# A change to a kernel

A Trainium2 kernel in raw Bass. Each change is traced through the code before it is run; then its result is given, and at the end why.

## The inputs

From the reference program:

~~~python
D_MODEL = 1024
BATCH = 1
SEQ = 512
DEPTH = 2
ATT_HEADS = 8
ATT_HEAD_DIM = 64
ATT_WIDTH = ATT_HEADS * ATT_HEAD_DIM
DILATED_PATTERNS = ((128, 1), (512, 4), (2048, 16))
ATT_BLOCK = 128
ROPE_THETA = 500000.0
ROPE_DIM = ATT_HEAD_DIM // 4
MLSTM_HEADS = 4
MLSTM_HEAD_DIM = 128
MLSTM_WIDTH = MLSTM_HEADS * MLSTM_HEAD_DIM
MLSTM_CHUNK = 64
CONV_WIDTH = 4
FORGET_BIAS = 3.0
D_FF = 4 * D_MODEL
NORM_EPS = 1e-6
COL_AQ = 0
COL_AK = COL_AQ + ATT_WIDTH
COL_AV = COL_AK + ATT_WIDTH
COL_MQ = COL_AV + ATT_WIDTH
COL_MK = COL_MQ + MLSTM_WIDTH
COL_MV = COL_MK + MLSTM_WIDTH
COL_MO = COL_MV + MLSTM_WIDTH
COL_MI = COL_MO + MLSTM_WIDTH
COL_MF = COL_MI + MLSTM_HEADS
COL_GA = COL_MF + MLSTM_HEADS
COL_GB = COL_GA + D_MODEL
D_IN = COL_GB + D_MODEL
DEPTH_2 = 1
SSD_HEADS = 16
SSD_HEAD_DIM = 64
SSD_INNER = SSD_HEADS * SSD_HEAD_DIM
SSD_GROUPS = 2
SSD_STATE = 128
SSD_CONV_DIM = SSD_INNER + 2 * SSD_GROUPS * SSD_STATE
SSD_CHUNK = 128
ATT_KV_HEADS = 2
IDX_HEADS = 4
def setup_inputs(seed=0):
    out = dict(first_inputs(seed))
    for name, value in second_inputs(seed + 1).items():
        if name != "x":
            out[name + "_2"] = value
    return out
def setup_inputs(seed=0):
    import zlib
    import numpy as np
    out = dict(_drawn_inputs(seed))
    spreads = {}
    factors = {'conv_b': 3.061}
    for name, (base, spread) in spreads.items():
        noise = np.random.default_rng([zlib.crc32(name.encode()), seed]).standard_normal(out[name].shape)
        drawn = base * np.exp(spread * noise) if base else spread * noise
        out[name] = jnp.asarray(drawn.astype(out[name].dtype))
    for name, factor in factors.items():
        out[name] = (out[name] * factor).astype(out[name].dtype)
    return out
~~~

## The kernel

This version passes the check below. Parts that the changes do not touch are left out, as marked.

~~~python
import math
from contextlib import ExitStack
import numpy as np
import concourse.bass as bass
from concourse import mybir
F32 = mybir.dt.float32
F32R = mybir.dt.float32r
I32 = mybir.dt.int32
ACT = mybir.ActivationFunctionType
ALU = mybir.AluOpType
AX = mybir.AxisListType
P = 128
T = 512
TT = T // P
D = 1024
KD = D // P
# ... lines 17 to 19 left out
SLOT = 2048
UC = SLOT // KD
UT = UC // P
ARENA = 25728
HEADS, HD = 8, 64
# ... lines 25 to 80 left out
    side, begin, budget = None, 0, 0
    def __init__(self, k, name, prev):
        self.k, self.name, self.prev, self.ends = k, name, prev, []
        self.base = dict(k.tallies.get(name, {}))
    def beside(self, side, begin, budget):
        self.side, self.begin, self.budget = side, begin, budget
# ... lines 87 to 95 left out
    def sem(self, name):
        key = f"{self.name}_{name}"
        if key not in self.k.named:
            self.k.named[key] = self.k.new_sem(key)
        return self.k.named[key]
    def at(self, name, n):
        return self.sem(name), n + self.base.get(name, 0)
# ... lines 103 to 116 left out
class Kern:
# ... lines 118 to 122 left out
    def at(self, name, off, cols, dt=F32, parts=P):
        assert off + cols <= self.arena_words, (name, off, cols)
        key = name, off, cols, dt, parts
        if key not in self.tiles:
            same = sum(1 for known in self.tiles if known[0] == name)
            self.tiles[key] = self.nc.alloc_sbuf_tensor_at(f"{name}_{same}" if same else name, [parts, cols], dt,
                                                           offset=self.arena + 4 * off)
        return self.tiles[key]
# ... lines 131 to 144 left out
    def hh(self, i):
        return self.hhi[:, i * T:(i + 1) * T]
    def hl(self, i):
        return self.hlo[:, i * T:(i + 1) * T]
    def stream_sems(self):
        self.landed = [self.new_sem(f"unit_landed_{i}") for i in range(2)]
        self.hi_done = self.new_sem("unit_hi_done")
        self.split = self.new_sem("unit_split")
        self.unit_used = self.new_sem("unit_used")
        self.units = 0
CHUNKS = SLOT // T
def wait_split(k, pe, u0, du=0, part=CHUNKS):
    pe.wait_ge(k.split, du * CHUNKS + (u0 * CHUNKS + part))
def parts(i, cols):
    return ((i + 1) * cols - 1) // T + 1
def units(k, n):
    k.units += n
    return k.units - n
def load_unit(k, sp, u0, du, src, cols):
    slot = k.slot(u0)
    if not (isinstance(du, int) and u0 + du < 2):
        sp.wait_ge(k.split, du * CHUNKS + (u0 - 1) * CHUNKS)
    n = src.shape[1]
    dst = k.wraw[:, slot * SLOT:slot * SLOT + n * cols].rearrange("p (k n) -> p k n", n=cols)
    sp.dma_start(dst, src).then_inc(k.landed[slot], 16)
def hi_unit(k, act, u0, du):
    slot = k.slot(u0)
    act.wait_ge(k.landed[slot], du * 8 + 16 * (u0 // 2 + 1))
    if not (isinstance(du, int) and u0 + du < 2):
# ... lines 174 to 183 stand in the diff
            .then_inc(k.split, 1)
    def one(slot, value):
        pool.wait_ge(k.hi_done, value)
        for a in range(slot * SLOT, (slot + 1) * SLOT, T):
            chunk(a)
    for c in range(CHUNKS):
        pool.wait_ge(k.hi_done, c + 1)
        chunk(c * T)
    one(1, 2 * CHUNKS)
    with pool.Fori(1, n // 2) as i:
        one(0, i * (2 * CHUNKS) + CHUNKS)
        one(1, i * (2 * CHUNKS) + 2 * CHUNKS)
    if n % 2:
        one(0, n * CHUNKS)
def fm_unit(k, pe, u0, kt, cols, xh, xl, outs, ready=None, done=None, between=None):
    a = k.slot(u0) * SLOT
    if ready:
        for i in range(kt):
            w = [slice(a + i * cols + c * P, a + i * cols + (c + 1) * P) for c in range(len(outs))]
            pe.wait_ge(*ready.at("hi", i + 1))
            for c, out in enumerate(outs):
                pe.matmul(out, k.whi[:, w[c]], xh(i), start=i == 0, stop=False, skip_group_check=True)
                pe.matmul(out, k.wlo[:, w[c]], xh(i), start=False, stop=False, skip_group_check=True)
            pe.wait_ge(*ready.at("lo", i + 1))
            for c, out in enumerate(outs):
                mm = pe.matmul(out, k.whi[:, w[c]], xl(i), start=False, stop=i == kt - 1, skip_group_check=True)
# ... lines 210 to 212 left out
    for c, out in enumerate(outs):
        for i in range(kt):
            w = slice(a + i * cols + c * P, a + i * cols + (c + 1) * P)
            pe.matmul(out, k.whi[:, w], xh(i), start=i == 0, stop=False)
            pe.matmul(out, k.whi[:, w], xl(i), start=False, stop=False)
# ... lines 218 to 223 left out
def fm_lead(k, pe, u, kt, cols, hand, outs, done):
    a = k.slot(u) * SLOT
    for i in range(kt):
# ... lines 227 to 229 left out
        for c, out in enumerate(outs):
            w = slice(a + i * cols + c * P, a + i * cols + (c + 1) * P)
            pe.matmul(out, k.whi[:, w], k.hh(i), start=i == 0, stop=False, skip_group_check=True)
            pe.matmul(out, k.wlo[:, w], k.hh(i), start=False, stop=False, skip_group_check=True)
    for c, out in enumerate(outs):
        for i in range(kt):
            w = slice(a + i * cols + c * P, a + i * cols + (c + 1) * P)
            if c == 0:
                pe.wait_ge(*hand.at("lo", i + 1))
            mm = pe.matmul(out, k.whi[:, w], k.hl(i), start=False, stop=i == kt - 1, skip_group_check=True)
# ... lines 240 to 242 left out
class Hand(Stage):
    ACC, SUMS, RSTD = 5, 6, 7
    def __init__(self, k, prev, tile, w, at, rstd, seed=KD - 1):
# ... lines 246 to 256 left out
    def x(self, t):
        return self.k.xT[:, t * T:(t + 1) * T]
    def hi(self, act, t):
        act.wait_ge(*self.tile(t))
        act.activation(self.k.hh(t), self.x(t), ACT.Copy, scale=self.w(t)).then_inc(self.sem("hi"), 1)
    def lo(self, dve, t):
        dve.wait_ge(*self.at("hi", t + 1))
        dve.scalar_tensor_tensor(self.k.hl(t), self.x(t), self.w(t), self.k.hh(t), ALU.mult, ALU.subtract)\
# ... lines 265 to 270 left out
        t, ps = self.order[n], self.k.ps[:, self.ACC, :]
# ... lines 272 to 299 left out
    def act(self, act):
# ... lines 301 to 305 left out
        act.activation(k.root[:, 0:TT], k.ps[:, self.SUMS, 0:TT], ACT.Sqrt, bias=k.eps[:, 0:1],
                       scale=1.0 / D).then_inc(self.sem("root"), 1)
# ... lines 308 to 310 left out
        act.activation(self.rstd, k.ps[:, self.RSTD, :], ACT.Copy).then_inc(self.sem("rstd"), 1)
    def diagonals(self, act, diag, cols, name):
        for i in range(TT):
            act.activation(diag[:, i * P:(i + 1) * P], self.k.const(C_ID), ACT.Copy, scale=cols[:, i:i + 1])\
# ... lines 315 to 319 left out
class TwoNorms(Hand):
# ... lines 321 to 330 left out
        t, ps = self.order[n], self.k.ps[:, self.ACC2, :]
# ... lines 332 to 356 left out
    def act(self, act):
# ... lines 358 to 362 left out
        act.activation(k.root[:, 0:TT], k.ps[:, self.SUMS, 0:TT], ACT.Sqrt, bias=k.eps[:, 0:1],
                       scale=1.0 / D).then_inc(self.sem("root"), 1)
        act.wait_ge(*self.at("first", 3))
        act.activation(self.root2, self.m2, ACT.Sqrt, bias=k.eps[:, 0:1], scale=1.0 / D)\
# ... lines 367 to 371 left out
        act.activation(self.rstd, k.ps[:, self.RSTD, :], ACT.Copy).then_inc(self.sem("rstd"), 1)
# ... lines 373 to 387 left out
        self.hand = hand
# ... lines 389 to 396 left out
class LastNorm(Hand):
# ... lines 398 to 404 left out
    def tile_act(self, act, t):
# ... lines 406 to 410 left out
        act.activation(self.x(t), self.x(t), ACT.Copy, scale=self.w(t)).then_inc(self.sem("hi"), 1)
    def tile_dve(self, dve, t):
        if t >= 2:
            self.add(dve, t - 1)
    def last_dve(self, dve):
        self.add(dve, KD - 1)
    def add(self, dve, t):
        dve.wait_ge(*self.at("squared", t + 1))
        if t > 1:
            dve.wait_ge(*self.at("added", t - 1))
        dve.tensor_tensor(self.acc, self.acc, self.sq[(t - 1) % self.SLOTS], ALU.add).then_inc(self.sem("added"), 1)
    def act(self, act):
        k = self.k
        act.activation(k.eps[:, 4:5], k.eps[:, 0:1], ACT.Sqrt)
        act.wait_ge(*self.at("sums", 1))
        act.activation(k.root[:, 0:TT], k.ps[:, self.SUMS, 0:TT], ACT.Sqrt, bias=k.eps[:, 0:1],
                       scale=1.0 / D).then_inc(self.sem("root"), 1)
class Job:
    def __init__(self, who, evac, c=None, tm=None, need=(), rows=P, post=None, move=None):
        self.who, self.evac, self.c, self.tm, self.need, self.rows, self.post = who, evac, c, tm, need, rows, post
        self.move, self.us = move, None
class Jobs(Stage):
    PIECE, LATER = 6, 4
    def __init__(self, k, name, prev, hand, before):
        super().__init__(k, name, prev)
        self.units, self.jobs, self.pieces = [], [], []
# ... lines 437 to 443 stand in the diff
        n = {f"bank{b}": (len(self.jobs) + 3 - b) // 4 for b in range(4)}
        return {**n, "job": self.early, "post": self.posts}
    def unit(self, src, kt, cols, xh, xl, jobs):
        u = units(self.k, 1)
        lead = not self.units
        short = not lead and self.words < SLOT
        self.words = kt * cols
        self.units.append((u, src, cols))
        for job in jobs:
            job.n, job.u, job.kt, job.cols, job.xh, job.xl = len(self.jobs), u, kt, cols, xh, xl
# ... lines 454 to 459 stand in the diff
            if job.post:
                self.posts += 1
            job.posts = self.posts
            if job.move:
                self.moves[len(self.units) - 1 + self.LATER] = job
            self.jobs.append(job)
            if lead:
                if job.last:
                    self.pieces.append(jobs)
                job.end = 1
                continue
            if job.c is not None:
                steps = [(job, None, i) for i in range(kt)]
                per = self.PIECE // 3
            else:
                steps = [(job, t, i) for t in range(job.tm[0], job.tm[1]) for i in range(kt)]
                per = self.PIECE * 2 // 3
            for a in range(0, len(steps), per):
                self.pieces.append(steps[a:a + per])
            job.end = len(self.pieces)
        return len(self.pieces)
    def wide(self, srcs, xh, xl, jobs):
        us = [units(self.k, 1) for _ in srcs]
        short = self.words < SLOT
        self.words = SLOT
        self.units += [(u, src, T) for u, src in zip(us, srcs)]
        for job in jobs:
# ... lines 487 to 491 left out
            self.jobs.append(job)
        half, per = KD // 2, self.PIECE // 3
        for n in range(2):
            for job in jobs:
                for a in range(n * half, (n + 1) * half, per):
                    self.pieces.append([(job, job.tm[0], i) for i in range(a, a + per)])
                job.end = len(self.pieces)
            if n == 0:
                self.marks.append((len(self.pieces), us[0]))
        return len(self.pieces)
    def wide_pe(self, pe, job, t, i):
# ... lines 503 to 505 left out
        a = k.slot(u) * SLOT + r * T
# ... lines 507 to 512 left out
        tok, w, out = slice(t * P, (t + 1) * P), slice(a, a + T), k.ps[:, b, :]
        pe.matmul(out, job.xh(i)[:, tok], k.whi[:, w], start=i == 0, stop=False, skip_group_check=True)
        pe.matmul(out, job.xl(i)[:, tok], k.whi[:, w], start=False, stop=False, skip_group_check=True)
        mm = pe.matmul(out, job.xh(i)[:, tok], k.wlo[:, w], start=False, stop=i == KD - 1, skip_group_check=True)
        if i == KD - 1:
            mm.then_inc(k.unit_used if job.last else self.sem("job"), 1)
# ... lines 519 to 528 left out
    def sp(self, sp):
        for n, (u, src, cols) in enumerate(self.units):
            if u:
                load_unit(self.k, sp, u, 0, src, cols)
            if n in self.moves:
                sp.wait_ge(*self.posted(self.moves[n]))
                self.moves[n].move(sp)
# ... lines 536 to 544 left out
    def lead_pe(self, pe, jobs):
        k = self.k
        for job in jobs:
            for s, v in job.need:
                pe.wait_ge(s, v)
        fm_lead(k, pe, jobs[0].u, jobs[0].kt, jobs[0].cols, self.hand, [k.ps[:, job.n, :] for job in jobs],
                [k.unit_used if job.last else self.sem("job") for job in jobs])
# ... lines 552 to 565 left out
    def step_pe(self, pe, job, t, i):
        k = self.k
        b, a = job.n % 4, k.slot(job.u) * SLOT + i * job.cols
        t0 = 0 if t is None else job.tm[0]
        if job.chunked and t in (None, t0) and i and parts(i, job.cols) > parts(i - 1, job.cols):
            wait_split(k, pe, job.u, part=parts(i, job.cols))
        if i == 0 and t in (None, t0):
# ... lines 573 to 575 left out
            for s, v in job.need:
                pe.wait_ge(s, v)
        if t is None:
            w = slice(a + job.c * P, a + job.c * P + job.rows)
            out, ops = k.ps[0:job.rows, b, :], [(k.whi[:, w], job.xh(i)), (k.whi[:, w], job.xl(i)),
# ... lines 581 to 583 left out
        else:
            _, t1, off, width, pitch = job.tm
            w = slice(a + off, a + off + width)
            tok = slice(t * P, (t + 1) * P)
            out = k.ps[:, b, (t - t0) * pitch:(t - t0) * pitch + width]
            ops = [(job.xh(i)[:, tok], k.whi[:, w]), (job.xl(i)[:, tok], k.whi[:, w]),
# ... lines 590 to 595 left out
            mm.then_inc(k.unit_used if job.last else self.sem("job"), 1)
# ... lines 597 to 619 left out
    def __init__(self, k, name, prev, jobs, upto=None, ends=None):
# ... lines 621 to 629 left out
class Rope(Stage):
    UNITS = 4
    def __init__(self, k, name, prev, qk, swapped):
        super().__init__(k, name, prev)
        self.qk, self.swapped = qk, swapped
        self.ends = [self.at("turned", self.UNITS)]
    def tally(self):
        return {"swapped": 64 * self.UNITS, "cos": self.UNITS, "sin": self.UNITS, "turned": self.UNITS}
    def move(self, j):
        half, w = ROPE_DIM // 2, slice(2 * j * T, (2 * j + 2) * T)
# ... lines 640 to 648 left out
    def dve(self, dve):
        k = self.k
        self.join(dve)
        both = lambda x: x.unsqueeze(1).broadcast_to([P, 2, T])
        for j in range(self.UNITS):
            self.side_out("dve", dve, 3 * j, 3 * self.UNITS)
            scale = -HD ** -0.5 if j < self.UNITS // 2 else 1.0
            w = slice(2 * j * T, (2 * j + 2) * T)
# ... lines 657 to 659 left out
            dve.scalar_tensor_tensor(tiles, tiles, scale, both(k.cos[:, :]), ALU.mult, ALU.mult)\
               .then_inc(self.sem("cos"), 1)
            self.side_out("dve", dve, 3 * j + 1, 3 * self.UNITS)
            dve.scalar_tensor_tensor(swapped, swapped, scale, both(k.sin[:, :]), ALU.mult, ALU.mult)\
# ... lines 664 to 667 left out
            dve.tensor_tensor(tiles, tiles, swapped, ALU.add).then_inc(self.sem("turned"), 1)
# ... lines 669 to 671 left out
class Attention(Stage):
    def __init__(self, k, name, prev, q, kk, v, mask, scr, ns, yhi, ylo, bias=None):
# ... lines 674 to 688 left out
    def tally(self):
        return {**{name: 2 * self.N for name in ("masked", "exp", "probs", "turned", "copied")},
# ... lines 691 to 695 left out
    def pe(self, pe):
        k = self.k
        self.join(pe)
        for n in range(self.N + 3):
# ... lines 700 to 709 left out
            if p is not None:
                pe.wait_ge(*self.at("copied", 2 * (n - 2)))
# ... lines 712 to 722 left out
            if 0 <= m < self.N:
                for j in range(2):
                    pe.wait_ge(*self.at("probs", 2 * m + j + 1))
                    if 2 * m + j:
                        pe.wait_ge(*self.at("copied", 2 * m + j))
# ... lines 728 to 730 left out
                    tr.then_inc(self.sem("turned"), 1)
# ... lines 732 to 765 left out
    def act(self, act):
        k = self.k
        self.join(act)
        for n in range(self.N + 3):
            self.side_out("act", act, 3 * n, self.steps)
            if n < self.N:
                w = (n % TT + 1) * P
                for j in range(2):
                    c = 2 * n + j
                    act.wait_ge(*self.at("masked", c + 1))
                    if n >= TT:
                        act.wait_ge(*self.at("turned", c - 2 * TT + 1))
                    act.activation(self.probs(n, j), self.ns[:, j * T:j * T + w],
                                   ACT.Exp, bias=self.stat[:, c:c + 1], scale=-1.0,
                                   accum_out=self.stat[:, 32 + c:33 + c]).then_inc(self.sem("exp"), 1)
            p = self.ended(n - 3)
            if p is not None:
                act.wait_ge(*self.at("values", p + 1))
                more = {"bias": self.bias(p)} if self.bias else {}
                act.activation(self.tile(self.yhi, p), k.ps[:, 7, :], ACT.Identity if self.bias else ACT.Copy,
                               **more).then_inc(self.sem("hi"), 1)
            m = n - 2
            if 0 <= m < self.N:
                p, i = divmod(m, TT)
                for j in range(2):
                    act.wait_ge(*self.at("turned", 2 * m + j + 1))
# ... lines 792 to 795 left out
                    act.activation(dst[:, :, 0:P],
                                   k.ps[:, 6, 0:(i + 1) * P].rearrange("p (b q) -> p b q", q=P),
                                   ACT.Copy).then_inc(self.sem("copied"), 1)
class Conv(Stage):
# ... lines 800 to 810 left out
        job = self.jobs[t]
        return self.side.posted(job) if job.post else self.side.read(job)
    def act(self, act):
        k = self.k
        self.join(act)
        for p in range(0, self.tiles + self.ahead, 2):
            if p < self.tiles:
                self.side.emit_out("act", act, self.jobs[p + 1].end)
            for t in range(p, min(p + 2, self.tiles)):
                act.wait_ge(*self.ready(t))
                act.activation(self.dst[:, t * T:(t + 1) * T], self.tap(t, 0), ACT.Identity,
                               bias=k.col(self.bcol + t), scale=k.col(self.wcol + t))\
# ... lines 823 to 851 left out
    def __init__(self, k, name, prev, tmp, out, w, pre, also=None):
# ... lines 853 to 897 left out
class Turn(Stage):
# ... lines 899 to 902 left out
    def tally(self):
        return {"turned": 1, "cols": 1}
    def pe(self, pe):
        k, p, n = self.k, slice(self.p0, self.p0 + self.n), self.n
# ... lines 907 to 910 left out
        tr.then_inc(self.sem("turned"), 1)
    def dve(self, dve):
        self.join(dve)
        dve.wait_ge(*self.at("turned", 1))
# ... lines 915 to 967 left out
class Mlstm(Stage):
# ... lines 969 to 1120 left out
    def act(self, act):
        k = self.k
        self.join(act)
        for n in range(MH * TT):
# ... lines 1125 to 1128 left out
            act.activation(e, e, ACT.Exp, scale=-1.0).then_inc(self.sem("decay"), 1)
        self.side_out("act", act, MH * (TT + 1), self.steps)
        act.wait_ge(*self.at("ssq", MH))
        act.activation(k.stat[:, 32:48], k.stat[:, 16:32], ACT.Sqrt, bias=k.eps[:, 0:1], scale=1.0 / MD)\
           .then_inc(self.sem("root"), 1)
        for h in range(MH):
            self.side_out("act", act, MH * (TT + 1) + 3 + h, self.steps)
            act.wait_ge(*self.at("yt", h + 1))
            act.activation(self.yhi[:, h * T:(h + 1) * T], self.yt[:, h * T:(h + 1) * T], ACT.Copy)\
               .then_inc(self.sem("hi"), 1)
# ... lines 1139 to 1149 left out
class Branches(Jobs):
# ... lines 1151 to 1157 left out
    def gate(self, wgate, half, bias=None, free=()):
        k = self.k
        self.gates = []
        for j in range(2):
            jobs = []
            for t in range(2 * j, 2 * j + 2):
# ... lines 1164 to 1169 left out
                def post(act, g=g, t=t):
                    more = {} if bias is None else {"bias": bias(4 * half + t)}
                    return act.activation(g, g, ACT.Tanh, scale=0.5, **more)
                jobs.append(Job("dve", evac, c=t % 2, post=post))
            at = self.unit(wgate(half * 512 + j * UC), KD, UC, k.hh, k.hl, jobs)
            self.gates += jobs
        return at
    def up(self, wup, kt, y, half, add, need=(), free=()):
# ... lines 1178 to 1180 left out
        for j in range(nup):
            jobs = []
            for c in range(w // P):
# ... lines 1184 to 1198 left out
                jobs.append(Job("dve", evac, c=c, need=need if t == 0 else ()))
# ... lines 1200 to 1202 left out
class Split(Stage):
    def __init__(self, k, name, prev, x, hi, lo, upto, tile, part=None):
        super().__init__(k, name, prev)
        self.x, self.hi, self.lo, self.upto, self.tile = x, hi, lo, upto, tile
# ... lines 1207 to 1212 left out
    def act(self, act):
        for t in range(self.t0, self.upto):
            s, v = self.tile(t)
            act.wait_ge(s, v)
            act.activation(self.hi[:, t * T:(t + 1) * T], self.x[:, t * T:(t + 1) * T], ACT.Copy)\
               .then_inc(self.sem("hi"), 1)
# ... lines 1219 to 1225 left out
class OutProj(Stage):
# ... lines 1227 to 1258 left out
        self.hand.ahead = self.u0 + 6
    def dve(self, dve):
        k = self.k
        for j in range(4):
            for c in range(2 * j, 2 * j + 2):
# ... lines 1264 to 1267 left out
                x = k.xT[:, c * T:(c + 1) * T]
# ... lines 1269 to 1280 left out
class Up(Stage):
# ... lines 1282 to 1296 left out
    def pe(self, pe):
        k = self.k
        def unit(j, du):
# ... lines 1300 to 1311 left out
            fm_unit(k, pe, self.u0 + j, KD, UC, k.hh, k.hl, outs, between=between).then_inc(k.unit_used, 1)
# ... lines 1313 to 1317 left out
    def out(self, x, j, du):
        w = UT * T
        return x[:, bass.ds(du * w + j * w, w)]
    def act(self, act):
        k = self.k
        def unit(j, du):
            w = UT * T
# ... lines 1325 to 1333 left out
            act.activation(self.out(self.fhi, j, du), f, ACT.Copy).then_inc(self.sem("hi"), 1)
# ... lines 1335 to 1339 left out
    def dve(self, dve):
        k = self.k
        self.join(dve)
        rstd = self.rstd.unsqueeze(1).broadcast_to([P, UT, T])
        def unit(j, du):
            w = UT * T
# ... lines 1346 to 1360 left out
class Glu(Stage):
# ... lines 1362 to 1377 left out
    def pe(self, pe):
        k = self.k
        def pair(i):
            first = isinstance(i, int)
            for j in range(2):
# ... lines 1383 to 1392 left out
                fm_unit(k, pe, self.u0 + j, KD, UC, k.hh, k.hl, outs,
# ... lines 1394 to 1397 left out
    def act(self, act):
        k = self.k
        def pair(i):
# ... lines 1401 to 1406 left out
            act.activation(self.tiles(self.fhi, i), self.f, ACT.Copy).then_inc(self.sem("hi"), 1)
        self.pairs(act, pair)
    def dve(self, dve):
        k = self.k
        self.join(dve)
        rstd = self.rstd.unsqueeze(1).broadcast_to([P, UT, T])
# ... lines 1413 to 1431 left out
class Down(Stage):
    hand = None
# ... lines 1434 to 1450 left out
    def pe(self, pe):
        k = self.k
        def unit(j, du, first=False, last=False):
            a = k.slot(self.u0 + j) * SLOT
            wait_split(k, pe, self.u0 + j, du)
            pe.wait_ge(*self.up.at("lo", du + (j + 1)))
            for n, c in enumerate((4, 5, 6, 7, 0, 1, 2, 3) if first else range(KD)):
# ... lines 1458 to 1460 left out
                for i in range(2):
                    w = slice(a + i * D + c * P, a + i * D + (c + 1) * P)
                    x = bass.ds(du * (2 * T) + (j * 2 + i) * T, T)
                    pe.matmul(k.ps[:, c, :], k.whi[:, w], self.fhi[:, x], start=first and i == 0,
                              stop=False, skip_group_check=True)
                    pe.matmul(k.ps[:, c, :], k.whi[:, w], self.flo[:, x], start=False, stop=False,
# ... lines 1467 to 1499 left out
    def dve(self, dve):
        k = self.k
        for c in range(KD):
# ... lines 1503 to 1506 left out
            x = k.xT[:, c * T:(c + 1) * T]
# ... lines 1508 to 1512 left out
class Params(Stage):
# ... lines 1514 to 1519 left out
    def turn_norm(self, pe):
        k = self.k
        pe.transpose(k.ps[:, 7, 0:KD], self.nrow[0:KD, :], k.const(C_ID)[0:KD, 0:KD])\
          .then_inc(self.sem("turned"), 1)
    def norm_dve(self, dve):
        k = self.k
        dve.wait_ge(*self.at("turned", 1))
        dve.tensor_copy(k.first[:, :], k.ps[:, 7, 0:KD]).then_inc(self.sem("cols"), 1)
    def turn(self, pe):
# ... lines 1529 to 1533 left out
        tr.then_inc(self.sem("turned"), 1)
    def dve(self, dve):
        k = self.k
        dve.wait_ge(*self.at("turned", 2))
# ... lines 1538 to 1548 left out
class Loads(Stage):
    def __init__(self, k, name, prev, params, angles, table, units):
        super().__init__(k, name, prev)
        self.params, self.angles, self.table, self.units = params, angles, table, units
    def sp(self, sp):
        k, p = self.k, self.params
# ... lines 1555 to 1561 left out
        sp.dma_start(k.cst[:, C_QK:C_INV], self.table[:, C_QK:C_INV]).then_inc(self.sem("table"), 16)
class Spread(Stage):
    def __init__(self, k, name, prev, bcasts):
        super().__init__(k, name, prev)
        self.bcasts = bcasts
        self.ends = [self.at("landed", 16 * len(bcasts))]
    def tally(self):
        return {"landed": 16 * len(self.bcasts)}
    def act(self, act):
        for dst, src in self.bcasts:
            act.dma_start(dst, src).then_inc(self.sem("landed"), 16)
class Fill(Stage):
    def __init__(self, k, name, prev, fills):
        super().__init__(k, name, prev)
        self.fills = fills
        self.ends = [self.at("filled", len(fills))]
    def tally(self):
        return {"filled": len(self.fills)}
    def dve(self, dve):
        self.join(dve)
        for ap, value in self.fills:
            dve.memset(ap, value).then_inc(self.sem("filled"), 1)
class Setup(Stage):
    def __init__(self, k, name, prev, x, params, loads):
        super().__init__(k, name, prev)
        self.x, self.params, self.loads = x, params, loads
# ... lines 1588 to 1594 stand in the diff
        self.params.turn_norm(pe)
        for t in range(TT):
            pe.wait_ge(*self.at(f"x{t}", 16))
            for c in range(KD):
                if t == 0 and c == KD - 1:
                    pe.wait_ge(*self.params.at("cols", 1))
                tr = pe.transpose(k.ps[:, c, t * P:(t + 1) * P],
                                  self.xtm[:, t * D + c * P:t * D + (c + 1) * P], k.const(C_ID))
                if t == TT - 1:
                    tr.then_inc(self.sem("turned"), 1)
    def act(self, act):
        k = self.k
# ... lines 1607 to 1619 stand in the diff
        self.hand.ahead = 2
    def dve(self, dve):
        k = self.k
# ... lines 1623 to 1632 stand in the diff
        for n in range(KD - 1):
            self.hand.add(dve, n)
class Angles(Stage):
    def __init__(self, k, name, prev, positions, table, at):
        super().__init__(k, name, prev)
        self.positions, self.table = positions, table
        self.posi = k.at("setup_positions", at[0], T, I32)
        self.w = [k.at(f"setup_w{i}", a, T) for i, a in enumerate(at[1:])]
        self.ends = [self.at("step", 16)]
    def loads(self, sp):
        sp.dma_start(self.k.cst[:, C_INV:C_END], self.table[:, C_INV:C_END]).then_inc(self.sem("pos"), 16)
        sp.dma_start(self.posi[:, :], self.positions.broadcast_to([P, T])).then_inc(self.sem("pos"), 16)
    def first(self, dve):
        k = self.k
        step = self.sem("step")
        dve.wait_ge(*self.at("pos", 32))
        pos, ang, rs, _ = (w[:, :] for w in self.w)
        dve.tensor_copy(pos, self.posi[:, :]).then_inc(step, 1)
        dve.wait_ge(step, 1)
        dve.tensor_scalar(ang, pos, k.cst[:, C_INV:C_INV + 1], None, ALU.mult).then_inc(step, 1)
        dve.wait_ge(step, 2)
        self.reduced(dve, rs, 0.0, 0.0, 2)
    def dve(self, dve):
        dve.wait_ge(*self.at("step", 9))
        self.reduced(dve, self.w[3][:, :], 0.25, math.pi / 2, 9)
    def reduced(self, dve, out, turn, shift, done):
# ... lines 1659 to 1662 left out
        hi = 6.28125
# ... lines 1664 to 1753 left out
class SsdPrep(Stage):
# ... lines 1755 to 1759 left out
    def pe(self, pe):
        k = self.k
        self.join(pe)
        for c in range(10):
# ... lines 1764 to 1769 left out
            tr.then_inc(self.sem("turned"), 1)
            self.side_pe(pe, c, self.STEPS)
        pe.wait_ge(*self.conv.at("silu", 12))
        for g in range(SG):
            for t in range(TT):
                a = slice((8 + g) * T + t * P, (8 + g) * T + (t + 1) * P)
                b = slice((10 + g) * T + t * P, (10 + g) * T + (t + 1) * P)
# ... lines 1777 to 1783 left out
    def act(self, act):
        k = self.k
        self.join(act)
        for c in range(0, 10, 2):
            self.side_out("act", act, c, self.STEPS)
            act.wait_ge(*self.at("turned", c + 1))
            act.activation(self.tm(c), k.ps[:, 4, :].rearrange("p (t f) -> p t f", t=TT), ACT.Copy)\
               .then_inc(self.sem("tm_act"), 1)
    def dve(self, dve):
        k = self.k
        self.join(dve)
        for c in range(1, 10, 2):
            self.side_out("dve", dve, c, self.STEPS)
            dve.wait_ge(*self.at("turned", c + 1))
# ... lines 1798 to 1805 left out
class Ssd(Stage):
# ... lines 1807 to 1863 left out
        bank = lambda b: k.ps[:, b:b + 2, :].rearrange("p b (h d) -> p (b h) d", d=SHD)
# ... lines 1865 to 1937 left out
    def act(self, act):
# ... lines 1939 to 1954 left out
        act.activation(k.stat[:, 4:8], k.stat[:, 0:4], ACT.Sqrt, bias=k.eps[:, 0:1], scale=1.0 / D)\
           .then_inc(self.sem("root"), 1)
        self.side_out("act", act, self.STEPS, self.STEPS)
class SsdOut(Stage):
# ... lines 1959 to 1962 left out
    def tally(self):
        return {"turned": KD, "hi": KD, "lo": KD}
    def pe(self, pe):
        k = self.k
        self.join(pe)
        for c in range(KD):
# ... lines 1969 to 1973 left out
            tr.then_inc(self.sem("turned"), 1)
            self.side_pe(pe, c, KD)
    def act(self, act):
        k = self.k
        self.join(act)
        for c in range(KD):
            if c % 2 == 0:
                self.side_out("act", act, c, KD)
            act.wait_ge(*self.at("turned", c + 1))
            act.activation(self.yhi[:, c * T:(c + 1) * T], k.ps[:, 4 + c % 4, :], ACT.Copy,
                           scale=k.col(self.wcol + c)).then_inc(self.sem("hi"), 1)
# ... lines 1985 to 1994 left out
class PoolMix(Stage):
# ... lines 1996 to 2011 left out
    def act(self, act):
# ... lines 2013 to 2015 left out
        for g in range(len(WINDOWS)):
            self.side_out("act", act, g, 5)
            act.wait_ge(*self.at("mixed", g + 1))
            act.activation(self.yhi[:, g * T:(g + 1) * T], k.ps[:, 4 + g, :], ACT.Copy,
                           scale=k.col(self.scol + g)).then_inc(self.sem("hi"), 1)
# ... lines 2021 to 2056 left out
class Dup(Stage):
    def __init__(self, k, name, prev, pairs):
        super().__init__(k, name, prev)
        self.pairs = pairs
        self.ends = [self.at("copied", 16 * len(pairs))]
    def act(self, act):
        self.join(act)
        for dst, src in self.pairs:
            act.dma_start(dst, src).then_inc(self.sem("copied"), 16)
class Select(Stage):
# ... lines 2067 to 2072 left out
    def pe(self, pe):
        k = self.k
        self.join(pe)
        for n in range((TT - 1) * IH):
# ... lines 2077 to 2079 left out
            r = slice(h % 2 * HD, (h % 2 + 1) * HD)
# ... lines 2081 to 2140 left out
class Store(Stage):
# ... lines 2142 to 2145 left out
    def pe(self, pe):
        k = self.k
        for t in range(TT):
            for c in range(KD):
# ... lines 2150 to 2155 left out
                tr = pe.transpose(k.ps[:, 2 * t + c // 4, c % 4 * P:(c % 4 + 1) * P],
                                  k.xT[:, c * T + t * P:c * T + (t + 1) * P], k.const(C_ID))
                if c % 4 == 3:
                    tr.then_inc(self.sem("turned"), 1)
# ... lines 2160 to 2163 left out
    def act(self, act):
        k = self.k
        self.join(act)
        for t in range(TT):
            act.wait_ge(*self.at("turned", 2 * t + 1))
            act.activation(self.half(t, 0), k.ps[:, 2 * t, :], ACT.Copy, scale=k.rtok[:, t:t + 1])\
               .then_inc(self.sem("low"), 1)
    def dve(self, dve):
        k = self.k
        self.join(dve)
        for t in range(TT):
            dve.wait_ge(*self.at("turned", 2 * t + 2))
# ... lines 2176 to 2216 left out
def adder(k, st):
    def add(cls, *a, prev=None, **kw):
        stage = cls(k, *a[:1], st[-1:] if prev is None else prev, *a[1:], **kw)
        stage.settle()
        st.append(stage)
        return stage
    return add
def first_steps(k, A, table, st):
    sets = []
    for l in range(DEPTH + 1):
# ... lines 2227 to 2239 left out
        sets.append((rows, k.pall[:, l * NPC:(l + 1) * NPC]))
    angles = Angles(k, "angles", [], A["positions"], table, (4096, 4608, 5120, 8224, 8736))
    params = Params(k, "all_params", sets, rows_of(A["norm_mix_w"], 0, 0, KD), 19008)
    loads = Loads(k, "loads", [], params, angles, table, [(weight(A["w_in"], 0, 0, D, AQ, UC), UC)])
    setup = Setup(k, "setup", [], A["x"], params, loads)
    params.free = setup.tile(KD - 1)
    st += [loads, setup]
    return setup, angles, params
def norm_col(k, l, c):
    return lambda t: k.col(l * NPC + c + t)
def first_layer(k, l, A, st, before, setup, angles, params):
# ... lines 2251 to 2261 left out
    mv = k.at("mv", o_mv, TT * MH * (MD + 1))
    mo = k.at("mo", o_mo, 4 * T)
    cv = k.at("conv_in", o_cv, 8 * (T + CONV - 1))
    mqk = k.at("conv_out", o_qk, 8 * T)
    vb = k.at("token_bias", o_vb, 520)
    rstd = k.at("rstd", 25184, T)[:, :]
    tmp = k.at("softplus_tmp", o_scr, 512)
    k.gr = k.at("gate_rows", o_scr + Mlstm.H_AT, 3 * T)
    k.gm = k.at("gate_maxima", o_mo + 2 * T, T)
    swapped = k.at("rope_swapped", o_ya, 8 * T)
    if l == 0:
        setup.swapped, setup.angles = swapped[:, :], angles
    ya = [k.at(f"ya_{p}", o_ya + i * 2048, 2048, F32R) for i, p in enumerate(("hi", "lo"))]
    yb = [k.at(f"yb_{p}", o_qk + i * 2048, 2048, F32R) for i, p in enumerate(("hi", "lo"))]
    before.hand = hand = Hand(k, [before], before.tile, norm_col(k, l, NMIX) if l else lambda t: k.first[:, t:t + 1],
                              20480, rstd)
    hand.settle()
    st += [hand] if l else [params, hand]
    spread = add(Spread, "spread", [(vb[:, a:a + n], A["b_in"][l:l + 1, c:c + n].broadcast_to([P, n]))
                                        for a, c, n in ((0, MV, 512), (512, MI, 8))])
    mv4 = mv[:, :].rearrange("p (t h d) -> p t h d", h=MH, d=MD + 1)
    cv3 = cv[:, :].rearrange("p (t w) -> p t w", w=T + CONV - 1)
    fill = add(Fill, "fill", [(mv[:, :].rearrange("p (g d) -> p g d", d=MD + 1)[:, :, MD:MD + 1], 1.0),
                              (cv3[:, :, 0:CONV - 1], 0.0)] + ([(swapped[:, :], 0.0)] if l else []), prev=[])
    w_in = A["w_in"]
# ... lines 2287 to 2293 stand in the diff
        def evac(dve, bank):
            for s, n in waits:
                dve.wait_ge(s, n)
            return dve.tensor_tensor(dst, k.ps[:, bank, :], rstd, ALU.mult)
        return Job("dve", evac, c=c % UT, post=post)
    def biased(dst, c, bcol, move=None):
        job = scaled(dst, c, lambda act: act.activation(dst, dst, ACT.Identity, bias=k.col(c0 + bcol)))
        job.move = move
        return job
    def wide(c0, job):
        return side.wide([weight(w_in, l, r, D // 2, c0, T) for r in (0, D // 2)], k.hh, k.hl,
                         [job(t) for t in range(TT)])
    def att_values(t):
        return Job("dve", lambda dve, bank: dve.tensor_scalar(
            v[:, t * T:(t + 1) * T], k.ps[:, bank, :], k.rtok[:, t:t + 1], None, ALU.mult), tm=(t, t + 1, 0, T, T))
    def conv_in(t):
        a = t * (T + CONV - 1) + CONV - 1
        return biased(cv[:, a:a + T], t, B1 + 12 + t)
    def values(t):
        def evac(dve, bank):
            for sem, n in spread.ends:
                dve.wait_ge(sem, n)
            return dve.scalar_tensor_tensor(
                mv4[:, t, :, 0:MD], k.ps[:, bank, :].rearrange("p (h d) -> p h d", d=MD), k.rtok[:, t:t + 1],
                vb[:, 0:T].rearrange("p (h d) -> p h d", d=MD), ALU.mult, ALU.add)
        return Job("dve", evac, tm=(t, t + 1, 0, T, T))
    def out_gate(t, waits=()):
        dst = mo[:, t * T:(t + 1) * T]
        return scaled(dst, t, lambda act: act.activation(
            dst, dst, ACT.Tanh, scale=0.5, bias=k.hbias[:, l * 20 + t:l * 20 + t + 1]), waits)
# ... lines 2324 to 2335 left out
    side.hooks = {1: [params.turn], 4: [hand.sums], 8: [hand.spread]} if l == 0 else \
# ... lines 2337 to 2351 left out
    def up(n, half, need, free):
        w, y = (("w_proj_att", ya), ("w_proj_mlstm", yb))[n]
        side.up(lambda c, cols: weight(A[w], l, 0, 512, c, cols), 4, (tiles(y[0]), tiles(y[1])), half, n > 0,
                need=need, free=free)
    if l == 0:
        st.append(angles)
    st.append(side)
    rest = add(Rest, "to_gates", side, gates_at + BESIDE1["turn"], gates_at, prev=[])
    at = gates_at + BESIDE1["turn"]
    if l == 0:
        rotary = Rotary(k, "rotary", [angles], angles)
        st.append(rotary)
# ... lines 2364 to 2368 left out
    at = forget.beside(side, at, BESIDE1["forget"])
    gates = add(Gates, "decay", spf, g8, k.maxima[l:l + 1, :])
    at = gates.beside(side, at, BESIDE1["gates"])
    rest = add(Rest, "to_rope", side, max(at, qkv_at), qk_at, prev=[])
    rope.prev = [rest, setup, rotary] if l == 0 else [rest]
    rope.settle()
    st.append(rope)
    at = rope.beside(side, max(at, qkv_at), BESIDE1["rope"])
# ... lines 2377 to 2381 left out
    at = att.beside(side, at, BESIDE1["att"])
# ... lines 2383 to 2385 left out
    st.append(conv)
    at = conv.beside(side, at, BESIDE1["conv"])
# ... lines 2388 to 2401 left out
    st.append(mlstm)
    at = mlstm.beside(side, at, BESIDE1["mlstm"])
# ... lines 2404 to 2410 left out
    proj.hand = hand = Hand(k, [proj], proj.tile, norm_col(k, l, NMLP), o_cv, rstd, seed=2)
    hand.settle()
    st.append(hand)
    f = [k.at(f"ff_{p}", i * 8192, 8192, F32R) for i, p in enumerate(("hi", "lo"))]
    scr = [k.at(f"ff_{p}", 16384 + i * 2048, 2048) for i, p in enumerate(("relu", "square"))]
    before = proj
    for half in range(2):
# ... lines 2418 to 2420 left out
        st.append(up)
        before = add(Down, "down", up, lambda j, i, half=half: weight(
            A["w_ff2"], l, i * 256 + (half * DFF // 2 + j * 256), 256, 0, D), 8, *f)
    return before
def second_layer(k, A, out, st, before):
# ... lines 2426 to 2442 left out
    s, at = {}, 0
# ... lines 2444 to 2451 left out
    before.hand = hand = TwoNorms(k, [before], before.tile, lambda t: k.fw[:, t:t + 1],
                                  lambda t: k.col(c0 + S_FIN1 + t), lambda t: k.fw[:, KD + t:KD + t + 1], 20480, rstd)
# ... lines 2454 to 2457 left out
    st.append(hand)
# ... lines 2459 to 2475 left out
    side = Branches(k, "side", hand, before, g, merged)
    def plain(c0, cols, jobs):
        return side.unit(weight(w_in, l, 0, D, c0, cols), KD, cols, k.hh, k.hl, jobs)
    def silu_z(j, t):
        return Job("act", lambda act, bank: act.activation(
            sz[:, t * D + j * T:t * D + (j + 1) * T], k.ps[:, bank, :], ACT.Silu, scale=k.rtok[:, t:t + 1]),
            tm=(t, t + 1, 0, T, T))
    def scaled(dve, dst, bank, p=slice(0, P), scale=1.0):
        return dve.scalar_tensor_tensor(dst, k.ps[p, bank, :], scale, rstd[p], ALU.mult, ALU.mult)
    def copy(dst, c, scale=1.0):
        return Job("dve", lambda dve, bank: scaled(dve, dst, bank, scale=scale), c=c)
    def k_out(dve, bank):
        scaled(dve, kd[0][0:HD, :], bank, slice(0, HD))
        return scaled(dve, kd[1][HD:P, :], bank, slice(HD, P))
# ... lines 2490 to 2493 left out
    def keys_out(dve, bank):
        scaled(dve, kd[0][HD:HD + IH, :], bank, slice(HD, HD + IH), IH ** -0.5 * HD ** -0.5)
        return scaled(dve, ki[0:HD, :], bank, slice(0, HD))
    def dt_out(dve, cols):
        for sem, n in spread.ends:
# ... lines 2499 to 2503 left out
    def xbc_unit(j):
        plain(XBC2 + j * UC, UC, [copy(xbc3[:, t, CONV - 1:], t % UT) for t in (2 * j, 2 * j + 1)])
        xbc_jobs.extend(side.jobs[-2:])
    def z_units(j):
        side.wide([weight(w_in, l, r, D // 2, Z2 + j * T, T) for r in (0, D // 2)], k.hh, k.hl,
# ... lines 2509 to 2512 left out
    dt_at = plain(DT2, SH, [Job("dve", lambda dve, bank: scaled(dve, dt_rows[0:SH, :], bank, slice(0, SH)),
# ... lines 2514 to 2522 left out
    side.hooks = {4: [hand.sums], 8: [hand.spread]}
# ... lines 2524 to 2529 left out
    st.append(side)
    at = dt_at + BESIDE2["turn"]
# ... lines 2532 to 2534 left out
        for sem, n in spread.ends:
# ... lines 2536 to 2538 left out
    at = dt.beside(side, at, BESIDE2["dt"])
    first = FirstNorm(k, hand)
    st.append(first)
    decay = add(DtPrep, "decay", rows, s, prev=[dt, first, Keys([dt.at("exp", 2)])])
    at = decay.beside(side, at, BESIDE2["decay"])
    conv = add(Conv, "conv", xbc, c, 12, c0 + S_CW, c0 + S_CB, xbc_jobs, 1, prev=[fill])
    at = conv.beside(side, at, BESIDE2["conv"])
    prep = add(SsdPrep, "prep", conv, c, xs, bt, cb, prev=[decay])
    assert xbc_jobs[-1].end <= at < z_at
    at = prep.beside(side, at, z_at - at)
    both = Dup(k, "dup_keys", [Keys(keys)], [(ki[HD:P, :], ki[0:HD, :])])
    both.settle()
    ssd = add(Ssd, "ssd", c, xs, bt, cb, rows, s, sz, o_scr, z_jobs, both, prev=[prep, decay])
    at = ssd.beside(side, z_at, BESIDE2["ssd"])
# ... lines 2553 to 2555 left out
    at = ssd_out.beside(side, at, q_at + 2 * UT * KD // 2 - at)
# ... lines 2557 to 2559 left out
    def branch(b, w, kt, y, need):
        for half in range(2):
            gate(b, half)
            at = up(b, w, kt, y, half, need)
# ... lines 2564 to 2566 left out
    def up(b, w, kt, y, half, need):
        return side.up(lambda c, n: weight(A[w], l, 0, kt * P, c, n), kt, (tiles(y[0]), tiles(y[1])), half, b > 0,
                       need=need.ends if half == 0 else (), free=ssd_out.ends)
# ... lines 2570 to 2574 left out
    at = sel.beside(side, at, BESIDE2["select"])
# ... lines 2576 to 2582 left out
    at = att.beside(side, ssd_at, BESIDE2["att"])
# ... lines 2584 to 2587 left out
    at = pool.beside(side, max(at, u_at), BESIDE2["pool"])
# ... lines 2589 to 2597 left out
    proj.hand = hand = Hand(k, [proj], proj.tile, norm_col(k, DEPTH, S_N2), 0, k.sin[:, :], seed=2)
    hand.settle()
    st.append(hand)
# ... lines 2601 to 2604 left out
    st.append(up)
    down = add(Down, "down", up, lambda j, i: weight(A["w_ffn_out_2"], l, i * 256 + j * 256, 256, 0, D), 11, *f)
    down.hand = norm = LastNorm(k, [down], down.tile, norm_col(k, DEPTH, S_FIN2), 22528)
    st.append(norm)
    add(Store, "store", norm, out)
def program(nc, A, table, out):
    with ExitStack() as ctx:
# ... lines 2612 to 2615 left out
        k.whi, k.wlo = k.keep("w_hi", 2 * SLOT, F32R), k.keep("w_lo", 2 * SLOT, F32R)
        k.xT = k.keep("xT", KD * T)
        k.wraw = k.keep("w_raw", 2 * SLOT)
# ... lines 2619 to 2630 left out
        k.ps = ctx.enter_context(nc.psum_tensor("ps", [P, 8, 512], F32))
# ... lines 2632 to 2634 left out
        setup, angles, params = first_steps(k, A, table, st)
        x = setup
        for l in range(DEPTH):
            x = first_layer(k, l, A, st, x, setup, angles, params)
# ... lines 2639 to 2645 left out
def kernel(**inputs):
# ... lines 2647 to 2655 left out
    table = nc.dram_tensor("constants_table", (P, C_END), F32, kind="ExternalInput").ap()
# ... lines 2657 to 2660 left out
~~~

## The check

Each version is built for the chip and then run in the instruction-level simulator with its race detector on. The run must end, and the outputs must be finite and agree with the reference within bounds. A version can fail by a data race, a semaphore race, a deadlock, NaN or inf, wrong values, a read of memory that it has not written, or a refusal by the build. The simulator fills memory that was never written with NaN and refuses most reads of bytes that still belong to an earlier tile.

## Change 1, to the kernel above

~~~diff
--- before.py
+++ after.py
@@ -174,10 +174,10 @@
         act.wait_ge(k.unit_used, du + (u0 - 1))
     act.activation(k.whi[:, slot * SLOT:(slot + 1) * SLOT], k.wraw[:, slot * SLOT:(slot + 1) * SLOT],
                    ACT.Copy).then_inc(k.hi_done, CHUNKS)
-def hi_first(k, act):
+def hi_first(k, act, c):
     act.wait_ge(k.landed[0], 16)
-    for a in range(0, SLOT, T):
-        act.activation(k.whi[:, a:a + T], k.wraw[:, a:a + T], ACT.Copy).then_inc(k.hi_done, 1)
+    w = slice(c * T, (c + 1) * T)
+    act.activation(k.whi[:, w], k.wraw[:, w], ACT.Copy).then_inc(k.hi_done, 1)
 def lo_units(k, pool, n):
     def chunk(a):
         pool.tensor_tensor(k.wlo[:, a:a + T], k.wraw[:, a:a + T], k.whi[:, a:a + T], ALU.subtract)\
@@ -437,7 +437,7 @@
         self.pos = {"pe": 0, "act": 0, "dve": 0}
         self.joined = set()
         self.early = self.posts = 0
-        self.moves = {}
+        self.moves, self.shared = {}, 0
         self.marks, self.marked = [], 0
         self.hand, self.before, self.hooks = hand, before, {}
     def tally(self):
@@ -454,6 +454,8 @@
             job.last, job.lead, job.chunked = job is jobs[-1], lead, short and job is jobs[0]
             if job.n < 4:
                 job.need = [*job.need, self.before.tile(job.n)]
+            if job.n < self.shared:
+                job.need.append(self.hand.at("hi", job.n + 1))
             if not job.last:
                 self.early += 1
             job.early = self.early
@@ -1588,7 +1590,7 @@
         self.xtm = k.at("setup_x", 0, TT * D)
         self.ends = [loads.at("table", 16)]
     def tile(self, t):
-        return self.at("fm_dve" if t % 2 else "fm_act", t // 2 + 1)
+        return self.at("copied", t + 1)
     def pe(self, pe):
         k = self.k
         pe.wait_ge(*self.loads.at("identity", 32))
@@ -1607,13 +1609,12 @@
         for t in range(TT):
             act.dma_start(self.xtm[:, t * D:(t + 1) * D], self.x[0, t * P:(t + 1) * P, :])\
                .then_inc(self.sem(f"x{t}"), 16)
-        hi_first(k, act)
         act.wait_ge(*self.params.at("cols", 1))
-        for c in range(0, KD, 2):
+        for c in range(KD):
             act.wait_ge(*self.at("turned", c + 1))
-            act.activation(k.xT[:, c * T:(c + 1) * T], k.ps[:, c, :], ACT.Copy).then_inc(self.sem("fm_act"), 1)
-            self.hand.hi(act, c)
-            self.hand.hi(act, c + 1)
+            act.activation(k.hh(c), k.ps[:, c, :], ACT.Copy, scale=self.hand.w(c)).then_inc(self.hand.sem("hi"), 1)
+            if c % 2:
+                hi_first(k, act, c // 2)
         hi_unit(k, act, 1, 0)
         for t in range(KD):
             self.hand.square(act, t)
@@ -1623,10 +1624,11 @@
         dve.memset(k.eps[:, :], EPS)
         dve.memset(self.swapped, 0.0)
         self.params.norm_dve(dve)
-        for c in range(1, KD, 2):
+        for c in range(KD):
             dve.wait_ge(*self.at("turned", c + 1))
-            dve.tensor_copy(k.xT[:, c * T:(c + 1) * T], k.ps[:, c, :]).then_inc(self.sem("fm_dve"), 1)
+            dve.tensor_copy(k.xT[:, c * T:(c + 1) * T], k.ps[:, c, :]).then_inc(self.sem("copied"), 1)
         dve.wait_ge(*self.params.at("cols", 1))
+        dve.wait_ge(*self.at("copied", KD))
         for t in range(KD):
             self.hand.lo(dve, t)
         self.angles.first(dve)
@@ -2287,7 +2289,7 @@
     g, merged = k.at("gate", o_scr + Mlstm.SCRATCH, 4 * T), k.at("merged", o_cv, 8 * T)
     side = Branches(k, "side", hand, before, g, merged)
     if l == 0:
-        side.prev = [hand, params]
+        side.prev, side.shared = [hand, params], UT
     def plain(c0, cols, jobs):
         return side.unit(weight(w_in, l, 0, D, c0, cols), KD, cols, k.hh, k.hl, jobs)
     def scaled(dst, c, post=None, waits=()):
~~~

### Trace

Step 1. The hunks, in order.
- `hi_first` takes `c` and rounds one 512-word chunk of slot 0 of `k.whi`, with `hi_done` +1.
- `Jobs` gains `self.shared = 0`. Jobs with `n < shared` also need `hand.at("hi", n + 1)`.
- `Setup.tile(t)` becomes `copied >= t + 1`, replacing `fm_dve`/`fm_act`.
- `Setup.act`: for c = 0..7, waits `turned`, reads PSUM bank c, writes `hh(c)` scaled, `hi` +1. After each odd c, one `hi_first` chunk. `hi_unit` and the squares follow.
- `Setup.dve`: for c = 0..7, waits `turned`, copies bank c to `xT` tile c, `copied` +1. Then `cols`, `copied` 8, and the `lo` loop.
- Layer 0 sets `side.shared = UT`.

Step 2. Constants: `UC = 2048 // 8 = 256`, `UT = 2`, `CHUNKS = 4`. Each tile is 512 fp32, which is one 2 KiB bank, so c = 0..7 uses banks 0..7. A `turned` count of c+1 means bank c has all four transposes, since PE issues them in order and increments at t = 3.

Step 3. Do the `hi_done` counts still fit? `hi_first(c // 2)` runs at c = 1, 3, 5, 7 with chunks 0, 1, 2, 3, one increment each. Pool waits `hi_done >= c + 1` for chunk c, so 1..4 match, and `hi_unit(1)` brings it to 8 = `2 * CHUNKS`. `one(1, 2 * CHUNKS)` matches. ACT is the only writer. This closes.

Step 4. Is the first unit starved? ACT issues tile 0, tile 1, chunk 0, tile 2, tile 3, chunk 1. Weight tile i needs words up to `(i+1)*256`, so chunk 0 serves i = 0, 1 and chunk 1 serves i = 2, 3. ACT in that loop waits only on `turned` and `landed[0]`; all transposes precede the side work on PE. No printed wait points back, so no cycle is found.

Step 5. Is the operand legal and defined? ACT reads fp32 PSUM and writes `k.hh(c)` in SBUF, with a `[P,1]` scale from `self.hand.w(c)`, which is `k.first[:, t:t+1]` for l = 0. DVE writes `k.first` in `norm_dve` and raises `cols`; ACT retains `params.at("cols", 1)`. The value is x·w, as before. `k.first` comes from bank 7 columns 0:8, and PE waits `cols` before t = 0, c = 7 overwrites them. This closes.

Step 6. Can PE overwrite a bank before both readers finish? Lead jobs n = 0, 1 need `copied` 1, 2 and also `hi` 1, 2; `fm_lead` is preceded by these needs in `lead_pe`. Jobs 2 and 3 need only `copied` 3, 4. PE reads `k.hh(i)` for all eight tiles in the lead; the waits there are in lines 227 to 229, not shown. The visible `wait_ge(*hand.at("lo", i + 1))` through i = 7 covers the bank writes of the jobs after the lead: `lo` t waits `hi` t+1, so `lo` 8 follows `hi` 8. `params.turn` is at hook 1, after the one lead piece. Banks 2 to 7 are covered against PE.

Step 7. `lo` on DVE reads `xT`, which DVE wrote. The added `dve.wait_ge(*self.at("copied", KD))` sits before the loop, giving `copied` = 8, and each `lo` waits `hi`. The Trainium skill's Vector page warns that DVE queue order does not make a same-engine read after write safe. This semaphore wait supplies it.

Step 8. What orders the two readers of one bank? First trip: `turned` reaches 1; ACT starts `activation(k.hh(0), k.ps[:, 0, :], ...)` and DVE starts `tensor_copy(k.xT[...0:T], k.ps[:, 0, :])`. ACT does not wait on `copied`, DVE does not wait on `hi` here. Middle trip c = 4: `turned` = 5 frees both onto bank 4. Last trip c = 7: both onto bank 7. The removed version used banks 0, 2, 4, 6 on ACT and 1, 3, 5, 7 on DVE, so it had no such pair. The Trainium skill's PSUM page counts ScalarE-read against VectorE-read on one bank and quadrant as a `PSUM_COLLISION`, with wrong data. All 128 partitions are used, so the quadrants coincide. This is an unordered bank conflict on eight banks. Whether the detector flags read against read is not visible.

Step 9. Which waits went with the removed `self.hand.hi(act, c)` calls? Each did `act.wait_ge(*self.tile(t))`, so ACT had seen every `xT` tile finished before the squares. Now every `xT` tile is written by DVE, and the ACT path to `self.hand.square(act, 0)` is: `cols`, `turned` 1..8, `landed[0]`, then `hi_unit(k, act, 1, 0)` with `landed[1] >= 16`. Its `unit_used` wait is skipped because `u0 + du < 2`. None follows from `copied`.

Step 10. Does `square` read `xT`? A mean square of the residual stream has `x(t)` as its natural source, and `hh` holds x·w, the weighted value. The body is in lines 265 to 270, not shown, so a wait of its own is neither shown nor excluded. If it has none, ACT reads `xT[:, 0:512]` with nothing ordering DVE's write. At run time eight DVE copies probably finish before ACT's eight reads, four chunks and unit 1, so values would likely be right while the order is still absent.

Step 11. `hand.add` on DVE uses bank 5 as `ACC`. It comes after DVE's own read of bank 5. Its body is not shown, but it consumes squares that ACT issues after `hi` 8, and ScalarE's queue is strict FIFO. No separate suspicion arises.

Step 12. Weighing. Semaphore totals, the scale operand, the PE overwrites and the `lo` reads hold. Two new unordered accesses remain: ACT and DVE reading the same PSUM bank after one `turned` value, certain in the printed code, and ACT's squares reading DVE-written `xT` after the `tile` waits were removed, dependent on a hidden body. Both are the same class. The bank pair is met first, at bank 0. The forecast is a data race; a pass is possible if reads do not conflict in the detector and `square` waits for its tile.

Verdict before the run: it fails with a data race (chance of passing: 40 in 100).

### Result

The version failed with a data race.

~~~text
PsumBankConflict: PSUM bank conflict (core 0): Activation READ(ps) and the earlier DVE READ(ps) both use PSUM bank 0, partitions 0-31, and nothing orders them: the earlier instruction is DVE instruction #4 and engine Activation is only synchronized with DVE instructions through #3.
Prior Instruction I-3004 : DVE TensorCopy wait:S[setup_turned]>=1 out=[dt.float32@xT_53_set:[[4096, 128], [1, 512]]] in=[dt.float32@ps_set:[[4096, 128], [1, 512]]]  update:S[setup_copied]++1
Current Instruction I-792 : ACT Activation wait:S[setup_turned]>=1 out=[dt.float32r@h_hi_49_set:[[4096, 128], [1, 512]]] in=[dt.float32@ps_set:[[4096, 128], [1, 512]], 0, dt.float32@first_norm_cols_58_set:[[8, 128], [1, 1]], 0] func=ActivationFunctionType.Copy  update:S[hand_hi]++1
~~~

## Trying a fix

Step 8: DVE copy I-3004 (DVE #4) and ACT I-792 both read bank 0 after `setup_turned` 1; ACT has seen DVE only through #3. ACT must wait for `copied` c + 1. Waiting there, rather than on DVE, also orders the squares of steps 9 and 10.

~~~diff
--- before.py
+++ after.py
@@ -1613,4 +1613,5 @@
         for c in range(KD):
             act.wait_ge(*self.at("turned", c + 1))
+            act.wait_ge(*self.at("copied", c + 1))
             act.activation(k.hh(c), k.ps[:, c, :], ACT.Copy, scale=self.hand.w(c)).then_inc(self.hand.sem("hi"), 1)
             if c % 2:
~~~

Each ACT read of bank c now follows DVE's copy, for all eight banks, and after c = 7 every `xT` tile is finished before the squares. DVE's copies wait only on `turned`, so the new wait closes no cycle, and no count changes. The remaining risk is a conflict in left-out lines, on banks 2 to 7 or in the hand's accumulation, that the first message hid. That seems small. Chance of passing: 87 in 100.

The patched version failed with a data race.

~~~text
RaceCondition: Single-core race (core 0)
WRITE(ps) without proper synchronization with prior op READ(ps) which is Activation instruction #12, but this WRITE is only synchronized with Activation instructions through #0.
Prior Instruction I-812 : ACT Activation wait:S[setup_copied]>=6 out=[dt.float32r@h_hi_49_set+2560:[[4096, 128], [1, 512]]] in=[dt.float32@ps_set+2560:[[4096, 128], [1, 512]], 0, dt.float32@first_norm_cols_58_set+5:[[8, 128], [1, 1]], 0] func=ActivationFunctionType.Copy  update:S[hand_hi]++1
Current Instruction I-840 : ACT Activation wait:S[setup_copied]>=8 out=[dt.float32@ps_set+2560:[[4096, 128], [1, 512]]] in=[dt.float32@xT_53_set+3584:[[4096, 128], [1, 512]], 0, 1, 0] func=ActivationFunctionType.Square  update:S[hand_squared]++1
~~~

### A second try, on top of the first

The first fault is gone: the bank 0 reads passed, and another fault that it hid now shows. ACT I-840 squares `xT` tile 7 (+3584) into `ps` +2560, bank 5, the `ACC` seed. Its only wait is `copied` 8, which orders DVE's copies. ACT #12, I-812, read bank 5 for `hh(5)`; ACT is synchronised with itself only through #0. Queue order does not supply that order. Before change 1, DVE read bank 5, and its `tile` count protected the seed; the new ACT read of `k.ps[:, c, :]` set the fault off. A repair can use a completion count of ACT's read. I-812 raises `hi` to 6; `hi` 8 before the squares covers all eight reads. The other reuses in `Setup` have counts: DVE waits `copied` 8, and the lead's `lo` waits cover `hi` 8.

~~~diff
--- before.py
+++ after.py
@@ -1618,4 +1618,5 @@
                 hi_first(k, act, c // 2)
         hi_unit(k, act, 1, 0)
+        act.wait_ge(*self.hand.at("hi", KD))
         for t in range(KD):
             self.hand.square(act, t)
~~~

ACT issues all eight `hi` increments before this wait, so it is always met and adds no cycle or count. It finishes the read of bank 5 before the seed is written. DVE's later adds follow `squared`, and thereby both engines' reads of that bank. What could still fail is a reuse of banks 6 or 7, or of scratch, in left-out lines that relied on the old split between engines. Chance of passing: 87 in 100.

The patched version passed the check.

The run confirms both waits: the detector accepts the bank reads and the seed write. It was not run on a chip. The patch cures both faults and gives up letting ACT read a bank before or beside DVE's copy. Bank 5 needed only `hi` 6; `hi` 8 asks slightly more. "ACT must wait" is too strong: DVE waiting for `hi` would also order the pair. The squares' order rested on left-out lines; I-840 shows `square` waiting for its tile.

## Why change 1 failed

Two engines' accesses to one PSUM bank and quadrant need an order, even read against read. The Trainium skill's PSUM page says that such a pair raises `PSUM_COLLISION`, and colliding readers mostly get wrong data. A chip would be harmed if the reads overlap, as their common trigger makes likely. Before the change ACT read even banks and DVE odd ones. For the second fault, the detector wants a wait or an explicit drain even between one engine's read and its own later write. Whether a chip would go wrong there is not shown.

The trace in hindsight. The forecast was right, and step 8 decided it; the result also settles its doubt, since the detector does flag read against read. Step 12 is false in "Two new unordered accesses remain", as it names them. Besides the bank pair, the second run showed ACT's seed write after ACT's own read of bank 5. The `copied` wait printed with that square shows that the left-out body of `square` waits for its tile, which closes the doubt of steps 9 and 10. Step 11 is false in "No separate suspicion arises": it looked only at DVE on bank 5 and leaned on ScalarE's queue order, which the detector did not accept. The patched version adds `hi` 8 there and passes. The timing in step 10 was a guess.

To carry over. When a change lets two engines access the same PSUM bank and quadrant, even if both only read, check that a semaphore orders the two accesses; a shared wait on the producer does not. Check too that each later write to the bytes read is ordered after the new read, also when ScalarE or VectorE does both.
